# A change to a kernel

A Trainium2 kernel in raw Bass. Each change is traced through the code before it is run; then its result is given, and at the end why.

## The inputs

From the reference program:

~~~python
D_MODEL = 1024
BATCH = 1
SEQ = 256
DEPTH = 2
NORM_EPS = 1e-6
D_FF = 2816
FFN_RES_SCALE = 0.5
A_HEADS = 8
A_HEAD_DIM = 64
A_PATTERNS = ((128, 1), (512, 4), (2048, 16))
A_BLOCK = 128
B_HEADS = 4
B_HEAD_DIM = 128
B_CONV = 4
B_CHUNK = 64
C_D_INNER = 2 * D_MODEL
C_HEAD_DIM = 64
C_HEADS = C_D_INNER // C_HEAD_DIM
C_GROUPS = 4
C_STATE = 128
C_CONV = 4
C_CHUNK = 64
A_WIDTH = A_HEADS * A_HEAD_DIM
B_WIDTH = B_HEADS * B_HEAD_DIM
EVEN_IN = 3 * A_WIDTH + 4 * B_WIDTH + 2 * B_HEADS
C_XBC = C_D_INNER + 2 * C_GROUPS * C_STATE
ODD_IN = C_D_INNER + C_XBC + C_HEADS
N_EVEN = (DEPTH + 1) // 2
N_ODD = DEPTH // 2
CTX_LEN = 256
GRID_W = 64
N_MIXERS = 3
DA_HEADS = 8
DA_HEAD_DIM = 64
DA_V_DIM = 2 * DA_HEAD_DIM
ROPE_F = DA_HEAD_DIM // 4
ROPE_THETA = 10000.0
Q_BLOCK = 128
FN_GROUPS = 8
FN_GROUP_DIM = D_MODEL // FN_GROUPS
HY_ORDER = 2
HY_EMB = 33
HY_BANDS = (HY_EMB - 1) // 2
HY_FILTER_HIDDEN = 64
HY_SIN_FREQ = 1.0
HY_FAST_DECAY = 0.3
HY_SLOW_DECAY = 1.5
TOP_K = 2
def setup_inputs(seed=0):
    out = dict(first_inputs(seed))
    for name, value in second_inputs(seed + 1).items():
        if name != "x":
            out[name + "_2"] = value
    return out
def setup_inputs(seed=0):
    import zlib
    import numpy as np
    out = dict(_drawn_inputs(seed))
    spreads = {}
    factors = {'odd_conv_b': 3.726,
     'ada_b_2': 2.765,
     'norm1_g_2': 8.0,
     'norm2_g_2': 7.253,
     'attn_lq1_2': 64.0,
     'attn_lk1_2': 64.0,
     'attn_lq2_2': 5.387,
     'attn_lk2_2': 4.903,
     'attn_subln_g_2': 8.0,
     'fnet_b_o_2': 59.048,
     'final_g_2': 8.131}
    for name, (base, spread) in spreads.items():
        noise = np.random.default_rng([zlib.crc32(name.encode()), seed]).standard_normal(out[name].shape)
        drawn = base * np.exp(spread * noise) if base else spread * noise
        out[name] = jnp.asarray(drawn.astype(out[name].dtype))
    for name, factor in factors.items():
        out[name] = (out[name] * factor).astype(out[name].dtype)
    return out
~~~

## The kernel

This version passes the check below. Parts that the changes do not touch are left out, as marked.

~~~python
from contextlib import ExitStack
import concourse.bass as bass
from concourse import mybir
F32 = mybir.dt.float32
F32R = mybir.dt.float32r
I32 = mybir.dt.int32
U32 = mybir.dt.uint32
ALU = mybir.AluOpType
ACT = mybir.ActivationFunctionType
AX_X = mybir.AxisListType.X
P = 128
TOKENS = 256
TB = TOKENS // P
DM = 1024
DC = DM // P
BANK = 512
# ... lines 17 to 95 left out
    for tb in range(TB):
# ... lines 97 to 103 left out
    for tb in range(TB):
# ... lines 105 to 112 left out
    for tb in range(TB):
# ... lines 114 to 119 left out
def build_block_kernel(nc, t, const, out):
    ctx = ExitStack()
    with ctx:
# ... lines 123 to 180 left out
        h_ready = sem("h_ready")
# ... lines 182 to 300 left out
        mo_link = sem("mo_link")
# ... lines 302 to 313 left out
        mo_end_y = sem("mo_end_y")
        mo_end_c = sem("mo_end_c")
# ... lines 316 to 405 left out
        y_first = scr[:, 0:2048].rearrange("p (b n) -> p b n", b=TB)
# ... lines 407 to 544 left out
        def _(pool):
# ... lines 546 to 625 left out
            pool.wait_ge(h_ready, n(h_ready))
            pool.dma_start(f_g, const[:, C_DFTG:C_DFTG + 384].rearrange("p (k n) -> p k n", k=3)).then_inc(tab_in, 16)
            pool.dma_start(f_l, const[:, C_DFTL:C_DFTL + 512].rearrange("p (b n) -> p b n", b=TB)).then_inc(tab_in, 16)
            for k in range(2):
                c = slice(4 * k, 4 * k + 4)
# ... lines 631 to 676 left out
            for k, dst in enumerate((y_first, y_second)):
# ... lines 678 to 682 left out
            for tb in range(TB):
                pool.tensor_scalar(y_first[:, tb, :], y_first[:, tb, :], p_gate[:, tb:tb + 1], None, ALU.mult).then_inc(mo_base, 1)
# ... lines 685 to 707 left out
        def _(act):
# ... lines 709 to 806 left out
            def y_high(tb, base, bank, scale, shift):
                t = slice(tb * P, (tb + 1) * P)
# ... lines 809 to 831 left out
            def to_dense():
# ... lines 833 to 837 left out
                half_root(1, h_ready)
# ... lines 839 to 887 left out
            def even():
# ... lines 889 to 920 left out
                def exps(i):
                    act.wait_ge(at_mx, n(at_mx))
                    for tb, k in ((0, slice(0, P)), (1, slice(P, 3 * P))):
# ... lines 924 to 1261 left out
            def fourier():
# ... lines 1263 to 1266 left out
                half_root(1, h_ready)
# ... lines 1268 to 1276 left out
            def experts():
# ... lines 1278 to 1286 left out
                half_root(1, h_ready)
# ... lines 1288 to 1314 left out
                for tb in range(TB):
                    half_root(tb, h_ready)
# ... lines 1317 to 1338 left out
        def _(dve):
# ... lines 1340 to 1378 left out
            def lo_ahead(k):
                lo(k)
                gp[0] -= k
                ahead[0] = k
# ... lines 1383 to 1410 left out
            def y_low(tb, base):
                t = slice(tb * P, (tb + 1) * P)
# ... lines 1413 to 1426 left out
            def add_post(tb, factor):
                dve.wait_ge(bt_done, n(bt_done))
                link(dve.reciprocal(rstd[:, tb:tb + 1], rt[:, tb:tb + 1]))
                for k in range(2):
                    cols = slice(k * BANK, (k + 1) * BANK)
                    dve.scalar_tensor_tensor(xn[:, tb, cols], ps[:, 2 * tb + k, :], rstd[:, tb:tb + 1], wbc[:, cols],
                                             ALU.mult, ALU.mult).then_inc(dve_link, 1)
                for k in range(2):
                    cols = slice(k * BANK, (k + 1) * BANK)
                    dve.wait_ge(dve_link, n(dve_link))
                    dve.scalar_tensor_tensor(h[:, tb, cols], xn[:, tb, cols], factor, h[:, tb, cols],
# ... lines 1438 to 1463 left out
            def gated(ff, tbs=TB, beside=None, scaled=False, sums=None, windows=None, row=False, led=False):
# ... lines 1465 to 1472 left out
                for i, (_, width) in enumerate(s):
# ... lines 1474 to 1485 left out
                    elif not row:
                        lo_ahead(2)
                    dve.wait_ge(silu_done, n(silu_done))
                    dve.wait_ge(gran_used, n.gran(up_end))
                    if scaled:
                        for tb in range(tbs):
                            at = slice(tb * BANK, tb * BANK + width)
# ... lines 1493 to 1556 left out
            def to_dense():
# ... lines 1558 to 1567 left out
                add_half(1, 0).then_inc(h_ready, 1)
# ... lines 1569 to 1578 left out
            def even():
# ... lines 1580 to 1703 left out
                for T in range(TB):
# ... lines 1705 to 1707 left out
                    for i in range(B_HEADS):
                        at = slice(i * P, (i + 1) * P)
# ... lines 1710 to 1712 left out
                for T in range(TB):
                    lo(2)
                    dve.wait_ge(ahi_done, n(ahi_done))
                    at = slice(T * P, (T + 1) * P)
# ... lines 1717 to 1721 left out
            def odd():
# ... lines 1723 to 1739 left out
                def weighted_x(g):
                    cols = slice(g * BANK, (g + 1) * BANK)
                    dve.wait_ge(o_tc, n(o_tc))
                    link(dve.tensor_tensor(eight(o_xdt[:, 0, :]), eight(o_x[:, 0, cols]), bc(of(T_DT, 0, g), C_DIM), ALU.mult))
                    dve.tensor_tensor(eight(o_xd), eight(o_xdt[:, 0, :]), bc(of(T_EDEC, 0, g), C_DIM), ALU.mult)
                    dve.tensor_tensor(eight(o_xdt[:, 1, :]), eight(o_x[:, 1, cols]), bc(of(T_DT, 1, g), C_DIM), ALU.mult).then_inc(og_x, 1)
# ... lines 1746 to 1759 left out
                def gate(g, T):
                    cols = slice(g * BANK, (g + 1) * BANK)
                    x = o_x[:, T, cols]
# ... lines 1763 to 1768 left out
                    dve.tensor_tensor(o_z[:, T, cols], o_z[:, T, cols], x, ALU.mult).then_inc(og_yz, 1)
# ... lines 1770 to 1862 left out
                for T in range(TB):
                    lo(2)
                    dve.wait_ge(og_hi, n(og_hi))
                    for i in range(4):
                        at = slice(T * P, (T + 1) * P)
# ... lines 1868 to 1888 left out
            def add_half(tb, bank, half=None):
                cols = slice(0, DM) if half is None else slice(BANK * half, BANK * half + BANK)
                link(dve.tensor_tensor(xn[:, tb, cols], banks(bank + 2 * tb, 2)[:, cols], wbc[:, cols], ALU.mult))
                return dve.tensor_tensor(h[:, tb, cols], h[:, tb, cols], xn[:, tb, cols], ALU.add)
# ... lines 1893 to 1895 left out
            def diff_attention():
# ... lines 1897 to 1934 left out
                lo_ahead(2)
                maxima(0)
                maxima(1)
                lo_ahead(3)
# ... lines 1939 to 1953 left out
            def fourier():
# ... lines 1955 to 1967 left out
                add_half(1, 0).then_inc(h_ready, 1)
# ... lines 1969 to 1993 left out
            def experts():
                end = gp[0]
                dve.wait_ge(br_done, BR_FNET)
                add_half(0, 4).then_inc(h_first, 1)
                link(dve.tensor_reduce(r_b, ps[:, 2, 0:64].rearrange("p (c e) -> p e c", c=DC), AX_X, ALU.add))
                lo_ahead(2)
                dve.wait_ge(gran_used, end)
                add_half(1, 4, 0).then_inc(h_first, 1)
                add_half(1, 4, 1).then_inc(h_ready, 1)
                half_rstd(0).then_inc(ro_dve, 1)
                for k in range(2):
                    dve.wait_ge(ro_pe, 2 + k)
                    dve.tensor_copy(xt[:, DM + BANK * k:DM + BANK * k + BANK], ps[:, 2 + k, :]).then_inc(ro_dve, 1)
                half_rstd(1).then_inc(ro_dve, 1)
                dve.wait_ge(ro_dve, 4)
                dve.wait_ge(mo_lg, n(mo_lg))
                for tb in range(TB):
                    ins = dve.scalar_tensor_tensor(r_lg[:, tb, :], ps[:, 0, 8 * tb:8 * tb + 8], rstd[:, tb:tb + 1], r_b, ALU.mult, ALU.add)
                link(ins)
                def best(value, oh):
                    link(dve.tensor_reduce(value, r_lg, AX_X, ALU.max))
                    link(dve.tensor_tensor(r_tmp, r_lg, bc(value, 8), ALU.is_ge))
                    link(dve.tensor_tensor(r_tmp, r_tmp, bc_mid(r_rev, TB), ALU.mult))
                    link(dve.tensor_reduce(r_g1, r_tmp, AX_X, ALU.max))
                    link(dve.tensor_tensor(oh, bc_mid(r_rev, TB), bc(r_g1, 8), ALU.is_equal))
                best(r_v1, r_oh1)
                link(dve.scalar_tensor_tensor(r_lg, r_oh1, NEG, r_lg, ALU.mult, ALU.add))
                best(r_v2, r_oh2)
                dve.tensor_tensor(r_q[:, R_SEL:R_SEL + 2, :], r_oh1, r_oh2, ALU.add).then_inc(mo_sel, 1)
                dve.tensor_tensor(r_d, r_v2, r_v1, ALU.subtract).then_inc(mo_sel, 1)
                dve.wait_ge(ro_act, 4)
                link(dve.tensor_scalar(r_g1, r_e, 1.0, None, ALU.add))
                link(dve.reciprocal(r_g1, r_g1))
                link(dve.tensor_tensor(r_g2, r_g1, r_e, ALU.mult))
                def gather_half(k):
                    dve.wait_ge(mo_x, n(mo_x))
                    for c in range(4):
                        cols = slice(c * P, (c + 1) * P)
                        ins = dve.tensor_scalar(mo_xe[k][:, cols], ps[:, 5 + 2 * k, cols],
                                                mod(MOD_A2)(4 * k + c), mod(MOD_B2)(4 * k + c), ALU.mult, ALU.add)
                    ins.then_inc(mo_xc, 1)
                def gather_out():
                    gather_half(0)
                    gather_half(1)
                def gathered_low(k):
                    dve.wait_ge(mo_xh, n(mo_xh))
                    dve.tensor_tensor(act_lo[:, 4 * k:4 * k + 4, 0:P], mo_xe[k].rearrange("p (c n) -> p c n", c=4),
                                      act_hi[:, 4 * k:4 * k + 4, 0:P].bitcast(F32), ALU.subtract).then_inc(mo_xl, 1)
                def gathered():
                    gathered_low(0)
                    gathered_low(1)
                dve.wait_ge(mo_lg, n(mo_lg))
                link(dve.tensor_copy(r_q[:, R_RANK:R_RANK + 2, :], ps[:, 0, 16:32].rearrange("p (b e) -> p b e", b=TB)))
                for tb in range(TB):
                    ins = dve.tensor_scalar(mo_P[:, tb, :], iota[:, 0:P], r_q[:, R_RANK + tb, 0:1], r_q[:, R_SEL + tb, 0:1],
                                            ALU.is_equal, ALU.mult)
                ins.then_inc(mo_link, 1)
                link(dve.tensor_scalar(r_cnt, ps[:, 0, 32:40], P + 0.5, None, ALU.is_ge))
                dve.tensor_copy(r_ids[:, 0:8], iota[:, P:P + 8])
                link(dve.tensor_reduce(r_ids[:, 11:12], r_cnt, AX_X, ALU.add))
                dve.tensor_scalar(r_ids[:, 12:13], r_ids[:, 11:12], N_EXPERTS - 1.0, None, ALU.add)
                dve.tensor_scalar(r_ids[:, 11:12], r_ids[:, 11:12], float(N_EXPERTS), None, ALU.add)
                link(dve.tensor_tensor(r_code, r_cnt, r_rev, ALU.mult))
                for k in range(MAX_EXTRA):
                    link(dve.tensor_reduce(r_ck[:, k:k + 1], r_code, AX_X, ALU.max))
                    dve.tensor_scalar(r_ohk[:, k, :], r_rev, r_ck[:, k:k + 1], None, ALU.is_equal)
                    link(dve.scalar_tensor_tensor(r_code, r_code, r_ck[:, k:k + 1], r_code, ALU.is_lt, ALU.mult))
                link(dve.tensor_scalar(r_ids[:, 8:11], r_ck, -1.0, float(N_EXPERTS), ALU.mult, ALU.add))
                link(dve.tensor_scalar(r_ids[:, 8:11], r_ids[:, 8:11], N_EXPERTS - 1.0, None, ALU.min))
                dve.tensor_copy(eid[:], r_ids[0:1, :]).then_inc(mo_ids, 1)
                for k in range(2):
                    gather_half(k)
                    dve.wait_ge(mo_xc, n.last(mo_xc) + k + 1)
                    gathered_low(k)
                dve.wait_ge(mo_ids, 1)
                def fetched(tb):
                    y = y_first[:, tb, :]
                    dve.wait_ge(mo_base, tb + 1)
                    dve.scalar_tensor_tensor(y, y_second[:, tb, :], p_gate[:, 2 + tb:3 + tb], y, ALU.mult, ALU.add).then_inc(mo_link, 1)
                def fetched_scaled(tb):
                    y = y_first[:, tb, :]
                    dve.wait_ge(mo_link, 2 + 2 * tb)
                    dve.tensor_tensor(y, y, wbc[:], ALU.mult).then_inc(mo_link, 1)
                def fetched_added(tb):
                    dve.wait_ge(mo_link, 3 + 2 * tb)
                    dve.tensor_tensor(h[:, tb, :], h[:, tb, :], y_first[:, tb, :], ALU.add)
                def moved(i):
                    if i == GATHERED_AT:
                        gather_out()
                    if i == FF_STEPS:
                        gathered()
                def moved_and_fetched(i):
                    if i == GATHERED_AT - 1:
                        dve.wait_ge(ro_act, 5)
                        fetched(0)
                    if i == GATHERED_AT:
                        fetched_scaled(0)
                    moved(i)
                    if i == FF_STEPS - 1:
                        fetched_added(0)
# ... lines 2094 to 2100 stand in the diff
                    start_blocks(n, b)
                    gated(FF2, 1, moved)
                    lo_ahead(2)
                    end_blocks(n)
# ... lines 2105 to 2124 stand in the diff
            dve.memset(xt[:, 0:P + BANK], 0.0)
            dve.memset(epsc[:], EPS).then_inc(rows_c, 1)
            dve.wait_ge(rows_t, 1)
            dve.tensor_copy(colv[:, V_NW:V_NW + 96], ps[:, 0, 0:96]).then_inc(rows_c, 1)
            dve.wait_ge(rows_c, 2)
            start(nw(0, 0))
            gated(FF1, scaled=True)
            dve.wait_ge(rows_t, 2)
            dve.tensor_copy(colv[:, 0:ROWS_A], ps[:, 4, 0:ROWS_A])
            dve.tensor_copy(colv[:, P:P + 96], ps[:, 4, P:P + 96])
            dve.tensor_copy(colv[:, V_ADAB:V_ADAB + 96], ps[:, 4, 256:352])
            dve.tensor_copy(identr[:], ident)
            dve.tensor_copy(negr[:], neg)
            dve.tensor_copy(colv[:, V_N1:V_N1 + 32], ps[:, 4, 352:384]).then_inc(rows_c, 1)
            boundary(0.5, nw(0, 2), 0)
            even()
            boundary(1.0, nw(0, 4), 0)
            gated(FF1, scaled=True, sums=0, windows=SUMS_FIRST)
            boundary(0.5, nw(1, 0), 0)
            gated(FF1, scaled=True, sums=0, windows=SUMS_SECOND)
            mod_columns(0)
            at_sum[0], credit[0] = 0, 0
            boundary(0.5, nw(1, 2), 4)
            odd()
            boundary(1.0, nw(1, 4), 0)
            gated(FF1, scaled=True, beside=context, windows=CTX_WINDOWS)
            to_attention(0.5)
            diff_attention()
            to_dense()
            row_diag(modv[:, MOD_G2:MOD_G2 + 8], rowd)
            gated(FF2, sums=1, windows=SUMS_DENSE, row=True, led=True)
            fourier()
            experts()
        @block.tensor
        def _(pe):
            n = Count()
            gp = [0]
            def three(out_ap, chunk, cols, g, o, width, start, stop):
                hi, lo = act_hi[:, chunk, cols], act_lo[:, chunk, cols]
                whi, wlo = w_hi[:, g % SPLITS, o:o + width], w_lo[:, g % SPLITS, o:o + width]
                pe.matmul(out_ap, hi, whi, start=start, stop=False)
                pe.matmul(out_ap, lo, whi, start=False, stop=False)
                return pe.matmul(out_ap, hi, wlo, start=False, stop=stop)
            def up(k, outs, between=None, ready=None):
                last = sum(granule(g // 2, 0)[0] for g in range(gp[0], gp[0] + k))
                chunk = 0
                for g in range(gp[0], gp[0] + k):
                    c, width, _ = granule(g // 2, g % 2)
                    pe.wait_ge(lo_done, n.gran(g + 1))
                    for i in range(c):
                        if ready is not None and chunk % 4 == 0:
                            pe.wait_ge(ready, n(ready))
                        for base, cols, bank in outs:
                            ins = three(ps[:, bank, 0:width], base + chunk, cols, g, i * width, width,
                                        chunk == 0, chunk == last - 1)
                        chunk += 1
                    ins.then_inc(gran_used, 1)
                    if between:
                        between(g - gp[0])
                gp[0] += k
            def h_transposes(tb, half, bank, first=False):
                if not first:
                    pe.wait_ge(hh_done, n(hh_done))
                for i in range(4):
                    c = 4 * half + i
                    ins = pe.transpose(ps[:, bank + i // 2, (i % 2) * P:(i % 2 + 1) * P], h[:, tb, c * P:(c + 1) * P], ident)
                ins.then_inc(ht_done, 1)
            def lead(bank, first=False):
                for tb in range(TB):
                    for k in range(4):
                        g = gp[0] + k
                        c, width, _ = granule(g // 2, g % 2)
                        pe.wait_ge(lo_done, g + 1)
                        pe.wait_ge(nlo_done, n(nlo_done))
                        for i in range(c):
                            ins = three(ps[:, bank + tb, 0:width], 2 * k + i, slice(tb * P, tb * P + P), g, i * width, width,
                                        k == 0 and i == 0, k == 3 and i == 1)
                        if tb:
                            ins.then_inc(gran_used, 1)
                        if tb == 0 and k == 1:
# ... lines 2205 to 2209 left out
            def down(chunks, first=False, final=False, tbs=TB, alo=False, bank=0, ready=None):
                for i, chunk in enumerate(chunks):
# ... lines 2212 to 2217 left out
                    for tb in range(tbs):
                        for nh in range(2):
                            ins = three(ps[:, bank + 2 * tb + nh, :], chunk, slice(tb * P, tb * P + P), g, nh * BANK, BANK,
# ... lines 2221 to 2223 left out
            def tail(chunks, free=None, act_low=None, bank=0, beside=None):
                for tb in range(TB):
                    if act_low:
                        pe.wait_ge(*act_low[tb])
                    for k, chunk in enumerate(chunks):
                        g = gp[0] + k
                        pe.wait_ge(lo_done, g + 1)
                        for nh in range(2):
                            ins = three(ps[:, bank + 2 * tb + nh, :], chunk, slice(tb * P, tb * P + P), g, nh * BANK, BANK, False, k == 3)
# ... lines 2233 to 2247 left out
            def to_attention():
                for k in range(4):
# ... lines 2250 to 2253 left out
                    for i in range(c):
                        for tb in range(TB):
                            three(ps[:, 4 + tb, 0:width], 2 * k + i, slice(tb * P, tb * P + P), g, i * width, width,
# ... lines 2257 to 2264 left out
            def lead_half(tb, base, bank, beside=None):
                for k in range(4):
# ... lines 2267 to 2271 left out
                    for i in range(c):
                        ins = three(ps[:, bank + tb, 0:width], base + 2 * k + i, slice(tb * P, tb * P + P), g, i * width, width,
# ... lines 2274 to 2283 left out
            def gated(ff, tbs=TB, beside=None, scaled=False, closing=None, sums=None, windows=None, row=False, ready=None, led=False):
                s = steps(ff)
                last = len(s) - 1
                blocks = [slice(tb * P, tb * P + P) for tb in range(tbs)]
# ... lines 2288 to 2348 left out
            def even():
                blocks = [slice(tb * P, tb * P + P) for tb in range(TB)]
# ... lines 2351 to 2378 left out
                def scores(i):
                    r, c = slice((i % 2) * A_DIM, (i % 2 + 1) * A_DIM), i // 2
# ... lines 2381 to 2522 left out
            def odd():
                blocks = [slice(tb * P, tb * P + P) for tb in range(TB)]
# ... lines 2525 to 2538 left out
                def c_times_b(g):
                    for T in range(TB):
                        tok = slice(T * P, T * P + P)
# ... lines 2542 to 2577 left out
                def half_down(chunks, tb, skip=0):
                    for k, chunk in enumerate(chunks):
                        g = gp[0] + skip + k
                        pe.wait_ge(lo_done, g + 1)
                        for nh in range(2):
                            ins = three(ps[:, 2 * tb + nh, :], chunk, slice(tb * P, tb * P + P), g, nh * BANK, BANK,
# ... lines 2584 to 2717 left out
            def diff_attention():
                rows = [slice(tb * P, tb * P + P) for tb in range(TB)]
# ... lines 2720 to 2755 left out
                def scores(u):
# ... lines 2757 to 2759 left out
                    for k in range(2):
                        r = slice(k * DA_DIM, (k + 1) * DA_DIM)
# ... lines 2762 to 2829 left out
                pe.wait_ge(row_read, n(row_read))
                for g in range(8):
                    if g % 4 == 0:
                        pe.wait_ge(ft_w, TB + g // 4 + 1)
                    out_g, z = ps[:, g // 2, (g % 2) * TOKENS:(g % 2 + 1) * TOKENS], f_z[:, g, :]
                    pe.matmul(out_g[:, 0:P + 1], f_g[:, 0, :], z[:, 0:P + 1], start=g % 2 == 0, stop=False)
                    pe.matmul(out_g[:, P + 1:TOKENS], f_g[:, 0, :], z[:, P - 1:0:-1], start=False, stop=False)
                    pe.matmul(out_g[:, 1:P], f_g[:, 1, :], z[:, P + 1:TOKENS], start=False, stop=False)
                    ins = pe.matmul(out_g[:, P + 1:TOKENS], f_g[:, 2, :], z[:, TOKENS - 1:P:-1], start=False, stop=g % 2 == 1)
                    if g % 2:
                        ins.then_inc(ft_x, 1)
                down(range(4), True, bank=4, ready=ft_lo)
                pe.wait_ge(ft_lo, n(ft_lo, 2))
                pe.matmul(ps[:, 2, 0:64], ones, r_wb.rearrange("p c e -> p (c e)"), start=True, stop=True)
                def turn(k):
                    if k == 2:
                        pe.wait_ge(h_first, 3)
                        for c in range(DC):
                            ins = pe.transpose(ps[:, c // 4, (c % 4) * P:(c % 4 + 1) * P], h[:, 0, c * P:(c + 1) * P], ident)
                        ins.then_inc(ro_pe, 1)
                tail(range(4, 8), bank=4, beside=turn)
            def experts():
                def logits(tb, k):
                    for c in range(4 * k, 4 * k + 4):
                        ins = pe.matmul(ps[:, 0, 8 * tb:8 * tb + 8], xt[:, tb * DM + c * P:tb * DM + c * P + P], r_wa[:, c, :],
                                        start=c == 0, stop=c == DC - 1)
                    return ins
                pe.wait_ge(ro_act, 1)
                logits(0, 0)
                logits(0, 1)
                for k in range(2):
                    pe.wait_ge(*((h_ready, 3) if k else (h_first, 4)))
                    for c in range(4):
                        at = (4 * k + c) * P
                        ins = pe.transpose(ps[:, 2 + k, c * P:(c + 1) * P], h[:, 1, at:at + P], ident)
                    ins.then_inc(ro_pe, 1)
                for k in range(2):
                    pe.wait_ge(ro_dve, k + 2)
                    ins = logits(1, k)
                ins.then_inc(mo_lg, 1)
                row_broadcast(sg, 2)
                pe.wait_ge(mo_sel, n(mo_sel))
                s0, s1 = r_q[:, R_SEL, :], r_q[:, R_SEL + 1, :]
                pe.matmul(ps[:, 0, 16:24], strict, s0, start=True, stop=True)
                pe.matmul(ps[:, 0, 24:32], ones, s0, start=True, stop=False)
                pe.matmul(ps[:, 0, 24:32], strict, s1, start=False, stop=True)
                pe.matmul(ps[:, 0, 32:40], ones, s0, start=True, stop=False)
                pe.matmul(ps[:, 0, 32:40], ones, s1, start=False, stop=True).then_inc(mo_lg, 1)
                def gather():
                    pe.wait_ge(mo_link, n(mo_link))
                    for k in range(2):
                        for c in range(4):
                            for tb in range(TB):
                                ins = pe.matmul(ps[:, 5 + 2 * k, c * P:(c + 1) * P], xn[:, tb, (4 * k + c) * P:(4 * k + c + 1) * P],
                                                mo_P[:, tb, :], start=tb == 0, stop=tb == TB - 1)
                        ins.then_inc(mo_x, 1)
                def turn_rows():
                    for k in range(2):
                        for c in range(4):
                            at = (4 * k + c) * P
                            ins = pe.transpose(ps[:, 5 + 2 * k, c * P:(c + 1) * P], mo_rows[:, at:at + P], ident)
                        ins.then_inc(mo_x, 1)
                pe.wait_ge(ro_act, 3)
                gather()
                pe.wait_ge(mo_ids, n(mo_ids))
                n_blocks = pe.value_load(eid[0:1, 11:12], min_val=N_EXPERTS, max_val=N_EXPERTS + MAX_EXTRA)
                with pe.Fori(0, n_blocks) as b:
                    start_blocks(n, b)
                    def beside(i):
                        if i == EVICT_AT:
                            pe.wait_ge(mo_y, n(mo_y))
                        if i == GATHER_AT:
                            pe.wait_ge(rows_io, b * 16 + 16)
                            pe.wait_ge(mo_xc, b * 2 + 2)
                            n(mo_x, 2)
                            turn_rows()
                    gated(FF2, 1, beside, ready=mo_xl)
                    end_blocks(n)
                pe.wait_ge(mo_p, n(mo_p))
                for tb in range(TB):
# ... lines 2910 to 2918 stand in the diff
            for _ in range(3):
                pe.matmul(ps[:, 3, :], xt[:, 0:P], xt[:, P:P + BANK], start=True, stop=True)
            pe.wait_ge(boot, BOOT)
            pe.transpose(ps[:, 0, 0:96], scr[0:96, 2 * P:3 * P], ident[0:96, 0:96]).then_inc(rows_t, 1)
            def more_rows():
                pe.wait_ge(boot_later, 16 * LATER)
                pe.transpose(ps[:, 4, 0:ROWS_A], scr[0:ROWS_A, 0:P], ident[0:ROWS_A, 0:ROWS_A])
                pe.transpose(ps[:, 4, P:P + 96], scr[0:96, P:2 * P], ident[0:96, 0:96])
                pe.transpose(ps[:, 4, 256:384], scr[:, 3 * P:4 * P], ident).then_inc(rows_t, 1)
            pe.wait_ge(rows_c, 2)
            h_transposes(0, 0, 6, True)
            h_transposes(0, 1, 0, True)
            lead(4, True)
            tail(gated(FF1, scaled=True, closing=more_rows), 0)
            lead(4)
            chunks, act_low = even()
            tail(chunks, 0, act_low)
            lead(4)
            tail(gated(FF1, scaled=True, sums=0, windows=SUMS_FIRST), 0)
            lead(4)
            tail(gated(FF1, scaled=True, sums=0, windows=SUMS_SECOND), 4)
            lead(0)
            chunks, act_low = odd()
            tail(chunks, 0, act_low)
            lead(4)
            tail(gated(FF1, scaled=True, windows=CTX_WINDOWS))
            to_attention()
            diff_attention()
            to_dense()
            tail(gated(FF2, sums=1, windows=SUMS_DENSE, row=True, led=True))
            fourier()
            experts()
_INS = ["x", "norm_w", "ffn_w_gate", "ffn_w_up", "ffn_w_down", "even_w_in", "even_conv_w", "even_a_log",
        "even_dt_bias", "even_head_norm_w", "even_w_out", "odd_w_in", "odd_conv_w", "odd_conv_b", "odd_dt_bias",
        "odd_a_log", "odd_d_skip", "odd_out_norm_w", "odd_w_out", "c_2", "ctx_2", "c_ctx_2", "ada_w_2", "ada_b_2",
        "norm1_g_2", "norm2_g_2", "attn_w_qkv_2", "attn_lq1_2", "attn_lk1_2", "attn_lq2_2", "attn_lk2_2",
        "attn_subln_g_2", "attn_w_o_2", "fnet_w_o_2", "fnet_b_o_2", "ff_w1_2", "ff_w3_2", "ff_w2_2",
        "moe_router_2", "moe_w1_2", "moe_w3_2", "moe_w2_2", "final_g_2"]
def kernel(**inputs):
    import numpy as _np
    import concourse.bacc as _bacc
    from concourse.bass_utils import run_bass_kernel_spmd as _run
    nc = _bacc.Bacc("TRN2", target_bir_lowering=False, num_devices=1, dynamic_dma_scratch_size=1024)
    arrays, args = {}, {}
    for name in _INS:
        a = _np.ascontiguousarray(inputs[name])
        arrays[f"in_{name}"] = a
        args[name] = nc.dram_tensor(f"in_{name}", a.shape, mybir.dt.from_np(a.dtype), kind="ExternalInput").ap()
    c = host_constants()
    arrays["constants"] = c
    const = nc.dram_tensor("constants", c.shape, F32, kind="ExternalInput").ap()
    out = nc.dram_tensor("out", (1, TOKENS, DM), F32, kind="ExternalOutput").ap()
    build_block_kernel(nc, args, const, out)
    r = _run(nc, [arrays], core_ids=[0])
    return r.results[0]["out"]
~~~

## The check

Each version is built for the chip and then run in the instruction-level simulator with its race detector on. The run must end, and the outputs must be finite and agree with the reference within bounds. A version can fail by a data race, a semaphore race, a deadlock, NaN or inf, wrong values, a read of memory that it has not written, or a refusal by the build. The simulator fills memory that was never written with NaN and refuses most reads of bytes that still belong to an earlier tile.

## Change 1, to the kernel above

~~~diff
--- before.py
+++ after.py
@@ -2094,7 +2094,6 @@
                         fetched(1)
                     if i == FF_STEPS:
                         fetched_scaled(1)
-                        fetched_added(1)
                 last = dve.value_load(eid[0:1, 12:13], min_val=N_EXPERTS - 1, max_val=N_EXPERTS + MAX_EXTRA - 1)
                 first_gran, first_ahead, first_at = gp[0], ahead[0], dict(n.at)
                 with dve.Fori(0, last) as b:
@@ -2105,20 +2104,19 @@
                 gp[0], ahead[0], n.at = first_gran, first_ahead, first_at
                 start_blocks(n, last)
                 gated(FF2, 1, moved_and_fetched)
-                lo_ahead(2)
                 n.block = None
                 dve.wait_ge(ctx_in, 48)
                 dve.wait_ge(mo_end, n(mo_end))
                 for nh in range(2):
                     cols = slice(nh * BANK, (nh + 1) * BANK)
                     dve.tensor_tensor(mo_ye[:, cols], ps[:, nh, :], wbc[:, cols], ALU.mult).then_inc(mo_end_y, 1)
-                for nh in range(2):
-                    cols = slice(nh * BANK, (nh + 1) * BANK)
-                    for tb in range(TB):
+                fetched_added(1)
+                for tb in range(TB):
+                    for nh in range(2):
+                        cols = slice(nh * BANK, (nh + 1) * BANK)
                         dve.wait_ge(mo_end_c, n(mo_end_c))
                         ins = dve.tensor_tensor(h[:, tb, cols], h[:, tb, cols], ps[:, LAST_BANK[nh][tb], :], ALU.add)
-                        if nh:
-                            ins.then_inc(h_ready, 1)
+                    ins.then_inc(h_ready, 1)
                 for tb in range(TB):
                     link(half_rstd(tb))
                     dve.scalar_tensor_tensor(xn[:, tb, :], h[:, tb, :], rstd[:, tb:tb + 1], fin_g, ALU.mult, ALU.mult).then_inc(fin, 1)
@@ -2910,9 +2908,10 @@
                     ins = pe.transpose(ps[:, 3, tb * P:(tb + 1) * P], mo_PG[:, tb, :], ident)
                 ins.then_inc(mo_end, 1)
                 pe.wait_ge(mo_ptc, n(mo_ptc))
-                for nh in range(2):
-                    pe.wait_ge(mo_end_y, n(mo_end_y))
-                    for tb in range(TB):
+                for tb in range(TB):
+                    for nh in range(2):
+                        if tb == 0:
+                            pe.wait_ge(mo_end_y, n(mo_end_y))
                         pe.matmul(ps[:, LAST_BANK[nh][tb], :], mo_PT[:, tb, :], mo_ye[:, nh * BANK:(nh + 1) * BANK],
                                   start=True, stop=True).then_inc(mo_end_c, 1)
             pe.wait_ge(rows_c, 1)
~~~

### Trace

1. The diff, in order.
 - `fetched_added(1)` leaves the `i == FF_STEPS` hook. It waits on `mo_link`, reads `y_first[:, 1, :]` and updates `h[:, 1, :]` in place.
 - `lo_ahead(2)` after the last peeled `gated` on DVE is dropped. It touches `w_lo`, `lo_done` and the counters.
 - `fetched_added(1)` now stands after the two `mo_ye` products.
 - The closing adds change from nh-outer to tb-outer, on `h`, `LAST_BANK`, `mo_end_c` and `h_ready`.
 - The PE closing matmuls become tb-outer, with the `mo_end_y` waits only at `tb == 0`.

2. Does the wait inside `fetched_added(1)` still hold? `mo_link` is raised to 1 by the last `mo_P` instruction. `fetched(0)` makes it 2, `fetched_scaled(0)` 3, `fetched(1)` 4 and `fetched_scaled(1)` 5. The wait is `3 + 2 * tb` = 5, and all five increments are issued before it in DVE program order. It cannot block, and it is met only once the scaled `y_first[:, 1, :]` is complete. Both reads of `wbc` are reads only.

3. Could `y_first` be overwritten before the later read? It is `scr[:, 0:2048]`. Where `mo_ye`, `mo_PG` and `mo_PT` live is not printed, so this stays open and carries no weight.

4. The removed `lo_ahead(2)`. Its body is `lo(k)`, `gp[0] -= k`, `ahead[0] = k`. In the loop it prepares the first two granules of the next block. After the peeled block no further `gated` or `lo` follows in `experts()`, and PE after its loop goes to the transposes and the `LAST_BANK` matmuls, which read `mo_PT` and `mo_ye` and no `w_lo`. So the two granules have no printed consumer. Whether ACT or a DMA queue waits on those last `lo_done` counts is left out.

5. Which waits went with it? Whatever `lo(2)` waits on concerns weight granules. The reads of banks 0 and 1 in the `mo_ye` products are still guarded by `dve.wait_ge(mo_end, n(mo_end))`. PE raises `mo_end` on its last transpose, after the block's matmuls, and MATMULs complete in program order on TensorE. That guard is intact.

6. PE closing counts, by hand. Trips are (tb,nh) = (0,0) with `mo_end_y` first value, (0,1) with the second, (1,0) and (1,1) with no wait. Two increments exist and two waits take them. The third trip reads `mo_ye[:, 0:512]`, covered by the first wait; the fourth reads 512:1024, covered by the second. Every matmul raises `mo_end_c`, so it gains 4.

7. DVE closing counts. Trips run (0,0), (0,1), (1,0), (1,1), each taking one more `mo_end_c`. PE produces `LAST_BANK[0][0]`, `[1][0]`, `[0][1]`, `[1][1]` in that same order, so the k-th wait matches the k-th bank. Compared with the old order, `[0][1]` is now written after both `mo_ye` products instead of after one, so a bank 0 or 1 reuse there is no less guarded. `[1][0]` waits for both in either order. The values of `LAST_BANK` are not printed.

8. `h_ready` still gains two: one after (0,1), one after (1,1). ACT takes them in `for tb in range(TB): half_root(tb, h_ready)`. At the first, both halves of `h[:, 0, :]` are added; at the second, both halves of `h[:, 1, :]`. The unmarked nh = 0 add precedes the marked one on the same in-order engine. No hang and no early ACT read.

9. Now the in-place update of `h[:, 1, :]`. Is its write ordered before the (1,0) add, which reads `h[:, 1, 0:512]`? The DVE stream is: `mo_ye` nh 0 (`mo_end_y` +1), `mo_ye` nh 1 (`mo_end_y` +1), wait `mo_link` 5, `h[:, 1, :] += y_first[:, 1, :]` with no `then_inc`, wait `mo_end_c` 1, add h0, wait 2, add h0 with `h_ready`, wait 3, add `h[:, 1, 0:512]`.

10. What can carry the completion of that update back to DVE? The `mo_end_c` waits come from PE matmuls, which depend on `mo_end_y`. Both `mo_end_y` increments belong to instructions issued before the update, so all four `mo_end_c` values may arrive while the update is still in flight. The first increment issued after it is `h_ready` on (0,1). ACT consumes that, and nothing returns to DVE before (1,0): the only waits in between are on `mo_end_c`. Thus no semaphore path joins the update to the (1,0) and (1,1) adds.

11. Was there a path before? Yes: `fetched_added(1)` was issued inside `gated`, before the `mo_ye` products. The `mo_end_y` increments followed it on in-order DVE, PE waited on them, and the `mo_end_c` waits brought that knowledge back. The move takes the update out from under this chain.

12. Does queue order suffice on one engine? The Trainium skill's VectorE page states that the DRAIN does not make a same-engine read-after-write safe and that a semaphore is what removes the hazard. It also records that one intervening DVE op removed the staleness as measured on the chip, and here two adds intervene, so silicon values might be right. A detector working from semaphores does not gain an edge from that. The kernel treats such pairs accordingly: `add_half` wraps the `xn` product in `link` before reading it, and `add_post` waits on `dve_link` even where another product stands between writer and reader. Each printed DVE write-then-read pair checked in `experts` has either `link` or a semaphore wait with a later increment covering the writer.

13. Tile row 0: `fetched_added(0)` stays in the hook at `FF_STEPS - 1`, before the `mo_ye` increments, so the h0 adds remain covered. The later read of `h[:, 1, :]` by the `fin_g` product goes through `h_ready` and ACT, which covers everything earlier on DVE. Only the (1,0) and (1,1) adds against the moved update are exposed.

14. Weighing: counts, banks and waits balance, so a deadlock is unlikely, and no operand is new. The fault met first is the unordered write and read (and rewrite) of `h[:, 1, :]` on VectorE, present on every schedule as a missing edge. The forecast is a reported data race. What could save the version is a detector that accepts two intervening instructions as order.

Verdict before the run: it fails with a data race (chance of passing: 14 in 100).

### Result

The version failed with a data race.

~~~text
RaceCondition: Single-core race (core 0)
READ(h) without proper synchronization with prior op WRITE(h) which is DVE instruction #2367, but this READ is only synchronized with DVE instructions through #2366.
Prior Instruction I-8170 : DVE TensorTensor wait:S[mo_link]>=5 out=[dt.float32@h_set+1024:[[2048, 128], [1, 1024]]] in=[dt.float32@h_set+1024:[[2048, 128], [1, 1024]], dt.float32@scr_set+1024:[[12800, 128], [1, 1024]]] op=AluOpType.add 
Current Instruction I-8176 : DVE TensorTensor wait:S[mo_end_c]>=3 out=[dt.float32@h_set+1024:[[2048, 128], [1, 512]]] in=[dt.float32@h_set+1024:[[2048, 128], [1, 512]], dt.float32@ps_set+2560:[[4096, 128], [1, 512]]] op=AluOpType.add 
~~~

## Trying a fix

Step 10 found it. I-8170 is the moved `fetched_added(1)`, which carries no `then_inc`; I-8176 is the (1,0) add, whose `mo_end_c` >= 3 descends from `mo_end_y` increments issued earlier. DVE #2367 therefore needs its own completion count, waited on before row 1 is read.

~~~diff
--- before.py
+++ after.py
@@ -2077,5 +2077,5 @@
                 def fetched_added(tb):
                     dve.wait_ge(mo_link, 3 + 2 * tb)
-                    dve.tensor_tensor(h[:, tb, :], h[:, tb, :], y_first[:, tb, :], ALU.add)
+                    return dve.tensor_tensor(h[:, tb, :], h[:, tb, :], y_first[:, tb, :], ALU.add)
                 def moved(i):
                     if i == GATHERED_AT:
@@ -2111,6 +2111,8 @@
                     cols = slice(nh * BANK, (nh + 1) * BANK)
                     dve.tensor_tensor(mo_ye[:, cols], ps[:, nh, :], wbc[:, cols], ALU.mult).then_inc(mo_end_y, 1)
-                fetched_added(1)
+                fetched_added(1).then_inc(mo_link, 1)
                 for tb in range(TB):
+                    if tb:
+                        dve.wait_ge(mo_link, 6)
                     for nh in range(2):
                         cols = slice(nh * BANK, (nh + 1) * BANK)
~~~

The update raises `mo_link` from 5 to 6, and the row 1 adds wait for 6, so both follow its completion while row 0 can proceed. The sixth increment follows a wait that counted the first five, so no printed lower wait races with it. The remaining risks are a left-out user of `mo_link` and a left-out ACT or DMA wait on the granules of the dropped `lo_ahead(2)`. The first message came close to the end, which favours a pass. Chance of passing: 83 in 100.

The patched version passed the check.

The run confirms that the sixth `mo_link` count orders the update before the row 1 adds and that no printed or left-out user of `mo_link` objects; it shows nothing of a chip, where the patched version was not run. The patch cures the fault for the check. It keeps the whole change and leaves the row 0 adds free of the new wait; only the row 1 adds give up issuing before the update completes.

## Why change 1 failed

The rule that decides is the checker's: on VectorE, too, a read needs a semaphore path from the write before it, or an explicit drain between them. In the passing kernel `fetched_added(1)` ran inside `gated`, before the `mo_ye` products, so the chain `mo_end_y`, PE, `mo_end_c` carried its completion back to DVE.

The Trainium skill's VectorE page agrees that DRAIN does not make a same-engine read after write safe. It also reports that one intervening DVE op removed the stale read as measured; here two adds intervene.

On a chip. Only the checker objects to this; by the code and the pages no harm to the result on a chip follows (not run).

The trace in hindsight. The decisive work is steps 9 and 10, and both hold. Step 11 correctly names the old protection, and step 12 keeps the chip measurement apart from the checker's rule. Recounted: `mo_link` reaches 5, `mo_end_c` gains 4, `h_ready` gains 2, and two adds intervene.

The result settles that two intervening instructions do not count as order for the detector. The pass of the patched version closes step 3 (`y_first` reuse) and step 4 (unused granules) for this check; both had rested partly on left-out lines.

To carry over. When an in-place update is moved later on one engine, find which semaphore carried its completion back to that engine's next reader, and check that the increment feeding that chain still comes after the update, or that another count raised at or after the update is waited on before the read, as in the patch.
